# A change to a kernel

A Trainium2 kernel in raw Bass. Each change is traced through the code before it is run; then its result is given, and at the end why.

## The inputs

From the reference program:

~~~python
D_MODEL = 1024
BATCH = 1
SEQ = 256
DEPTH = 1
DEC_BATCH = 8
DEC_SEQ = 1
PAST_LEN = 2048
PAGE_SIZE = 128
C_CONF = D_MODEL
CONF_GROUPS = 16
K_CONF = 31
D_INNER = D_MODEL
SSM_HEAD_DIM = 64
N_SSM_HEADS = D_INNER // SSM_HEAD_DIM
N_SSM_GROUPS = 4
D_STATE = 128
K_SSM = 4
CHUNK = 128
CONV_DIM = D_INNER + 2 * N_SSM_GROUPS * D_STATE
D_MIX = C_CONF + D_INNER
IN_COLS = 2 * C_CONF + D_INNER + CONV_DIM + N_SSM_HEADS
N_EXPERT_GROUPS = 4
EXPERTS_PER_GROUP = 4
N_EXPERTS = N_EXPERT_GROUPS * EXPERTS_PER_GROUP
TOP_K = 2
D_FF_EXPERT = D_MODEL // 2
PLE_DIM = 256
EPS = 1e-6
kernel_name = 'hybrid_conv_ssd_hmoe_step'
~~~

The reference program's inputs, by name, type and shape:

~~~text
x_prompt: float32 [1, 256, 1024]
x_sample: float32 [8, 1, 1024]
p_prompt: float32 [1, 1, 256, 256]
p_sample: float32 [1, 8, 1, 256]
state_conf_conv: float32 [1, 8, 30, 1024]
state_ssm_conv: float32 [1, 8, 3, 2048]
state_ssm: float32 [1, 8, 16, 64, 128]
g_mix: float32 [1, 1024]
w_in: float32 [1, 1024, 5136]
conf_dw_w: float32 [1, 31, 1024]
conf_dw_b: float32 [1, 1024]
conf_ln_g: float32 [1, 1024]
conf_ln_b: float32 [1, 1024]
ssm_conv_w: float32 [1, 4, 2048]
ssm_conv_b: float32 [1, 2048]
dt_bias: float32 [1, 16]
a_log: float32 [1, 16]
d_skip: float32 [1, 16]
ssm_norm_g: float32 [1, 1024]
w_out: float32 [1, 2048, 1024]
g_ffn: float32 [1, 1024]
w_rg: float32 [1, 1024, 4]
b_rg: float32 [1, 4]
w_re: float32 [1, 1024, 16]
b_re: float32 [1, 16]
w_gate_e: float32 [1, 16, 1024, 512]
w_up_e: float32 [1, 16, 1024, 512]
w_down_e: float32 [1, 16, 512, 1024]
g_ple: float32 [1, 1024]
w_ple_gate: float32 [1, 1024, 1024]
w_ple: float32 [1, 256, 1024]
g_final: float32 [1024]
~~~

## The kernel

This version passes the check below. Parts that the changes do not touch are left out, as marked.

~~~python
from contextlib import ExitStack
import numpy as np
import concourse.bass as bass
from concourse import mybir
ALU = mybir.AluOpType
ACT = mybir.ActivationFunctionType
AX = mybir.AxisListType
F32 = mybir.dt.float32
I32 = mybir.dt.int32
P = 128
D = 1024
KD = D // P
NPR = 256
NSM = 8
T = NPR + NSM
KC = 31
KS = 4
NH = 16
HD = 64
NG = 4
NX = 16
Q = 128
NE = 16
CAP = 64
MAXQ = -(-T // CAP)
PAIRS = NE // 2
FF = 512
EPS = 1e-6
SLOT = 2048
MIXR = 4
MOER = 12
NWIN = 20
NWOUT = 8
MOE_SLOT = [8, 4, 5, 6, 7, 9, 10, 11, 0, 1, 2, 3]
W_IN_ORDER = [(c[0], int(c[1])) for c in "g0 x0 x1 g1 x2 x3 g2 g3 x4 x5 g4 g5 x6 x7 g6 g7 z0 z1 z2 z3".split()]
NEARLY = 14
AFTER_ITEM = [range(30, 31), range(31, 32), range(32, 34), range(34, 35), range(35, 37), range(37, 38), range(38, 39),
              range(39, 40)]
Z_SILU = 38
POOL_CONV = 3
NORM_BANK = [None, 4, 0, 4, 5]
AT = {ki: n for n, ki in enumerate(W_IN_ORDER)}
TOK = [(0, 128), (128, 128), (256, 8)]
PRM = {}
_at = 0
for _n, _w in (("g_mix", 8), ("conv_b", 8), ("ln_g", 8), ("ln_b", 8), ("ssm_g", 8), ("g_ffn", 8), ("g_ple", 8),
               ("g_final", 8), ("d_skip", 8), ("xconv_b", 16), ("conv_w", 8 * KC), ("xconv_w", 16 * KS)):
    PRM[_n] = (_at, _w)
    _at += _w
NPRM = _at
def build(nc, xT, pT, w_in, w_dt, w_out, w_moe, w_router, b_router, w_pleg, w_ple, params, hparams,
          conf_s, ssm_s, state_s, yT, conf_p_out, ssm_p_out, h_p_out, conf_s_out, ssm_s_out, h_s_out):
    with ExitStack() as ctx:
        def sb(name, shape, dt=F32):
            return ctx.enter_context(nc.sbuf_tensor(name, shape, dt))
        def sem(name):
            return ctx.enter_context(nc.semaphore(name))
# ... lines 58 to 66 left out
        warm = sb("warm", [P, 12])
        glu = sb("glu", [P, KD, KC - 1 + NPR])
        cat = sb("cat", [P, 2 * KD, T])
        xraw = sb("xraw", [P, NX, KS - 1 + NPR])
        xraw_s = sb("xraw_s", [P, NX, KS, NSM])
        xbc = sb("xbc", [P, NX, T])
        btok = sb("btok", [P, 2, NG, P])
        hst = sb("hst", [P, D])
# ... lines 75 to 80 left out
        hp = sb("hp", [NH, 2])
        hs = sb("hs", [NH, 6, T])
        htok = sb("htok", [P, 6, NH])
        chd = sb("chd", [P, KD, 16])
# ... lines 85 to 88 left out
        outer = scratch[:, 8192:10240].rearrange("p (q b n) -> p q b n", q=2, b=NSM)
        glu_s = scratch[:, 10240:12224].rearrange("p (j k b) -> p j k b", j=KD, k=KC)
        pr_s = xraw_s[:, :, :, :].rearrange("p a b c -> p (a b c)")
        part = outer[:, :, :, :].rearrange("p q b n -> p q (b n)")
# ... lines 93 to 111 left out
        before = c0[:, 896:1024]
        ones = c0[:, 1024:1152]
        r0 = mexp[:, :, :, :].rearrange("p a b c -> p (a b c)")
        def small(at, n):
            return r0[:, at:at + 3 * n].rearrange("p (t n) -> p t n", t=3)
# ... lines 117 to 137 left out
        ps = ctx.enter_context(nc.psum_tensor("ps", [P, 8, 512], F32))
        XT = [2, 3, 5, 6]
        BC = [4, 7]
        SC = [7, 2, 1]
        SC_N = [3, 3, 2]
        def par(name, i=0, n=None):
            a, w = PRM[name]
            return prm[:, a + i:a + i + (1 if n is None else n)]
# ... lines 146 to 159 left out
        dve_self = sem("dve_self")
        pool_self = sem("pool_self")
        conv_done = sem("conv_done")
        conv_s_done = sem("conv_s_done")
        xconv_done = sem("xconv_done")
        xbc_ready = sem("xbc_ready")
        ln_mean = sem("ln_mean")
# ... lines 167 to 171 left out
        a_out_ready = sem("a_out_ready")
        dt_act = sem("dt_act")
        dt_dve = sem("dt_dve")
        hrow_ready = sem("hrow_ready")
        htok_psum = sem("htok_psum")
        htok_ready = sem("htok_ready")
# ... lines 178 to 260 left out
            def read(n):
                if n < NWIN:
                    sp.wait_ge(proj_ready, 2 * n + 2)
                elif n < NWIN + NWOUT // 2:
                    sp.wait_ge(out_used, n - NWIN + 1)
                else:
                    sp.wait_ge(o_psum, 2 * (n - NWIN - NWOUT // 2) + 2)
# ... lines 268 to 311 left out
        def _(pool):
# ... lines 313 to 317 left out
            g.memset(eps[:, :], EPS)
            g.memset(glu[:, :, 0:KC - 1], 0.0)
            g.memset(xraw[:, :, 0:KS - 1], 0.0).then_inc(pool_self, 1)
            pool.wait_ge(pool_self, 1)
            g.affine_select(out=ident[:, :], in_=ident[:, :], compare_op=ALU.not_equal, fill=1.0, base=0,
                            pattern=[[-1, P]], channel_multiplier=1)
            g.affine_select(out=causal[:, :], in_=causal[:, :], compare_op=ALU.is_ge, fill=0.0, base=0,
                            pattern=[[1, P]], channel_multiplier=-1).then_inc(consts, 1)
            pool.dma_start(glu_s[:, :, 0:KC - 1, :], conf_s).then_inc(in_cs, 16)
            pool.dma_start(xraw_s[:, :, 0:KS - 1, :], ssm_s).then_inc(in_ss, 16)
            pool.dma_start(state, state_s).then_inc(in_st, 16)
            def new_states(i):
                pool.wait_ge(outer_ready, i + 1)
                g.tensor_tensor(state[:, i], state[:, i], outer[:, i % 2], ALU.add).then_inc(snew_ready, 1)
                pool.wait_ge(snew_ready, i + 1)
                pool.dma_start(h_s_out[:, i], state[:, i]).then_inc(out_h_s, 16)
            def add_part(q):
                n = min(4, KC - 4 * q) * NPR
                pool.wait_ge(part_ready, q + 1)
                if q > 1:
                    pool.wait_ge(part_used, q - 1)
                g.tensor_tensor(part_sum[:, 0:n], part_sum[:, 0:n], part[:, q % 2, 0:n], ALU.add).then_inc(part_used, 1)
            pool.wait_ge(in_cs, 16)
            for j in range(KD):
                pool.wait_ge(proj_evac, 2 * AT["g", j] + 2)
                g.tensor_tensor(glu[:, j, KC - 1:], asg[:, 0, j % 2, 0:NPR], asg[:, 1, j % 2, 0:NPR], ALU.mult)
                g.tensor_tensor(glu_s[:, j, KC - 1, :], asg[:, 0, j % 2, NPR:T], asg[:, 1, j % 2, NPR:T],
                                ALU.mult).then_inc(glu_ready, 1)
                for q in {POOL_CONV: (1, 2, 3), POOL_CONV + 1: (4,), POOL_CONV + 2: (5, 6, 7)}.get(j, ()):
# ... lines 347 to 386 left out
        def _(act):
            a = nc.scalar
            n_self = [0]
            def link(ins):
                n_self[0] += 1
                ins.then_inc(act_self, 1)
                act.wait_ge(act_self, n_self[0])
# ... lines 394 to 397 left out
            def load_table(func):
                a.activation(warm[:, n_warm[0]:n_warm[0] + 1], eps[:, 0:1], func)
                n_warm[0] += 1
            def square(i, c, out):
                a.activation(out[:, c, :], h[:, c, :], ACT.Square).then_inc(sq_ready, 1)
            def root(i, out=None):
                act.wait_ge(stat_ready, i)
                o = ps[:, NORM_BANK[i], 0:T]
                link(a.activation(o, o, ACT.Ln, bias=eps[:, 0:1]))
                a.activation(o if out is None else out, o, ACT.Exp, scale=-0.5).then_inc(rs_ready, 1)
# ... lines 408 to 414 left out
            act.wait_ge(in_h, 16)
            a.activation(hs[:, 0, :], ps[0:NH, 7, 0:T], ACT.Identity, bias=hp[:, 0:1]).then_inc(dt_act, 1)
            act.wait_ge(dt_act, 1)
            a.activation(hs[:, 1, :], hs[:, 0, :], ACT.Abs).then_inc(dt_act, 1)
            act.wait_ge(dt_act, 2)
            a.activation(hs[:, 1, :], hs[:, 1, :], ACT.Exp, scale=-1.0).then_inc(dt_act, 1)
            a.activation(hp[:, 1:2], hp[:, 1:2], ACT.Exp).then_inc(dt_act, 1)
            def evacuate(n):
                kind, i = W_IN_ORDER[n // 2]
# ... lines 424 to 436 left out
            def products(q):
                act.wait_ge(glu_ready, POOL_CONV + 1)
                act.wait_ge(in_prm, 16)
                if q >= 3:
                    act.wait_ge(part_used, q - 2)
                for k in range(4 * q, min(4 * q + 4, KC)):
                    dst = part[:, q % 2] if q else part_sum
                    src, w = glu[:, POOL_CONV, k:k + NPR], par("conv_w", POOL_CONV * KC + k)
                    out = dst[:, (k - 4 * q) * NPR:(k - 4 * q + 1) * NPR]
                    if k == 0:
# ... lines 447 to 452 left out
            for s in range(NEARLY):
# ... lines 454 to 457 left out
                if s == 5:
                    act.wait_ge(dt_dve, 1)
                    for c in range(2):
                        a.activation(hs[:, 4, c * Q:(c + 1) * Q], hs[:, 3, c * Q:(c + 1) * Q], ACT.Exp, scale=-1.0,
                                     bias=hs[:, 3, (c + 1) * Q - 1:(c + 1) * Q])
                    a.activation(hs[:, 4, NPR:T], hs[:, 5, NPR:T], ACT.Exp).then_inc(dt_act, 1)
            def exp_of(i):
                act.wait_ge(dif_ready, i + 1)
                a.activation(mexp[:, i % 2, :, :], mexp[:, i % 2, :, :], ACT.Exp).then_inc(exp_ready, 1)
            def exp_carry(i):
                if i > NG:
                    act.wait_ge(y_psum, i)
                a.activation(ea[:, :, :], ps[:, BC[i % 2], :].rearrange("p (r n) -> p r n", r=4), ACT.Exp)\
                    .then_inc(ea_ready, 1)
# ... lines 472 to 484 left out
            def keep_c(gr):
                act.wait_ge(cbc_psum, gr + 1)
                if gr >= 2:
                    act.wait_ge(y_s_ready, 2 * gr - 2)
                a.activation(cbc[:, gr % 2].rearrange("p (a b) n -> p a (b n)", a=2), ps[:, 2:4, :], ACT.Copy)\
                    .then_inc(cbc_ready, 1)
            for m in range(0, NX, 2):
                act.wait_ge(xconv_done, m // 2 + 1)
                a.activation(xbc[:, m:m + 2, 0:NPR], xbc[:, m:m + 2, 0:NPR], ACT.Silu).then_inc(xbc_ready, 1)
            evacuate(2 * NEARLY)
            evacuate(2 * NEARLY + 1)
            for c in range(2):
                act.wait_ge(btok_psum, c + 1)
                a.activation(btok[:, c, :, :], ps[:, BC[c], :].rearrange("p (g n) -> p g n", g=NG), ACT.Copy)\
                    .then_inc(btok_ready, 1)
            act.wait_ge(xconv_done, NX // 2 + 1)
            a.activation(xbc[:, :, NPR:T], xbc[:, :, NPR:T], ACT.Silu).then_inc(xbc_ready, 1)
            exp_of(0)
# ... lines 503 to 553 left out
            for j in range(KD):
                act.wait_ge(pw_psum, j + 1)
                a.activation(pw[:, j, :], ps[:, 7 * (j % 2), 0:T], ACT.Copy).then_inc(pw_ready, 1)
            load_table(ACT.Silu)
            act.wait_ge(xg_psum, 1)
            a.activation(xg.rearrange("p (b c) n -> p b (c n)", b=2), ps[:, 5:7, :], ACT.Copy).then_inc(xg_ready, 1)
            act.wait_ge(routes, 1)
            end = act.value_load(nsteps[0:1, 1:2], min_val=PAIRS + 1, max_val=PAIRS * MAXQ + 1)
            steps = act.value_load(nsteps[0:1, 0:1], min_val=PAIRS, max_val=PAIRS * MAXQ)
            last_adds = act.value_load(nsteps[0:1, 2:3], min_val=3 * PAIRS - 1, max_val=3 * PAIRS * MAXQ - 1)
            with act.Fori(1, end) as step:
                act.wait_ge(gate_done, step)
                a.activation(silu_e, ps[:, 0, :], ACT.Silu).then_inc(silu_ready, 1)
                act.wait_ge(hidt_psum, step)
                a.activation(hidt, ps[:, 2, :].rearrange("p (k n) -> p k n", k=4), ACT.Copy).then_inc(hidt_ready, 1)
                act.wait_ge(xg_psum, step + 1)
                a.activation(xg.rearrange("p (b c) n -> p b (c n)", b=2), ps[:, 5:7, :], ACT.Copy).then_inc(xg_ready, 1)
                for o in range(2):
                    act.wait_ge(y_done[o], step)
                    a.activation(ysb[:, 4 * o:4 * o + 4].rearrange("p c n -> p (c n)"), ps[:, 3 + o, :], ACT.Copy)\
                        .then_inc(ytok_ready[o], 1)
            load_table(ACT.Ln)
            for c in range(KD):
                act.wait_ge(sc_added[c % 3], (last_adds if c % 3 < 2 else 2 * steps) + c // 3)
                square(3, c, cat)
            root(3, rs_gate)
            load_table(ACT.Sigmoid)
            for j in range(KD):
                act.wait_ge(gate_scaled, j + 1)
                a.activation(sg[:, j % 4, :], sg[:, j % 4, :], ACT.Sigmoid).then_inc(gate_sig, 1)
                if j == KD - 1:
                    load_table(ACT.Ln)
                if j:
                    act.wait_ge(h_ple, j)
                    square(4, j - 1, cat)
            act.wait_ge(h_ple, KD)
            square(4, KD - 1, cat)
            root(4)
        @block.tensor
        def _(pe):
            mm = nc.tensor.matmul
            tr = nc.tensor.transpose
            def mean_of(x, bank, w, n0=0, n=KD):
                for k in range(n):
                    ins = mm(ps[:, bank, 0:T], w[:, :], x[:, n0 + k, 0:T], start=(k == 0), stop=(k == n - 1))
                return ins
            def mean_square(i, x, c):
                pe.wait_ge(sq_ready, KD * (i - 1) + c + 1)
                ins = mm(ps[:, NORM_BANK[i], 0:T], mean_k[:, :], x[:, c, :], start=(c == 0), stop=(c == KD - 1))
                if c == KD - 1:
                    ins.then_inc(stat_ready, 1)
            pe.wait_ge(consts, 1)
            for c in range(KD):
                mean_square(1, cat, c)
            pe.wait_ge(in_dt, 16)
            for k in range(KD):
                pe.wait_ge(u_ready, k + 1)
                ins = mm(ps[0:NH, 7, 0:T], wdt[:, k, :], u[:, k, :], start=(k == 0), stop=(k == KD - 1))
            ins.then_inc(dt_ready, 1)
            def project(n):
                s, q = divmod(n, 2)
                if q == 0:
                    pe.wait_ge(mix_loaded[s % MIXR], 16 * (s // MIXR + 1))
                wv = ring[:, s % MIXR, :].rearrange("p (k n) -> p k n", k=KD)
                if n >= 4:
                    pe.wait_ge(proj_evac, n - 3 if s <= NEARLY else n - 1)
                for k in range(KD):
                    ins = mm(ps[:, n % (4 if s < NEARLY else 2), 0:T], wv[:, k, q * P:(q + 1) * P], u[:, k, :],
                             start=(k == 0), stop=(k == KD - 1))
                ins.then_inc(proj_ready, 1)
            def spread(i):
                c, gr = divmod(i, NG)
                if i < 2:
                    pe.wait_ge(btok_ready, i + 1)
                else:
                    pe.wait_ge(dif_ready, i - 1)
                    if i - 2 >= NG:
                        pe.wait_ge(ea_ready, i - 2 - NG + 1)
                for r in range(4):
                    hd = 4 * gr + r
                    ins = mm(ps[:, BC[i % 2], r * P:(r + 1) * P], ident[0:NH, hd:hd + 1].to_broadcast([NH, P]),
                             hs[:, 3, c * Q:(c + 1) * Q], start=True, stop=True)
                ins.then_inc(bc_psum, 1)
            def item(i):
                c, gr = divmod(i, NG)
                bank = 5 + i % 2
                pe.wait_ge(m_ready, i + 1)
                if c == 1:
                    pe.wait_ge(ce_ready, gr + 1)
                if i >= 2:
                    pe.wait_ge(y_ready, i - 1)
                else:
                    pe.wait_ge(cb_ready, i + 1)
                for r in range(4):
                    hd = 4 * gr + r
                    q = (r % 2) * HD
                    o = ps[q:q + HD, bank, (r // 2) * P:(r // 2 + 1) * P]
                    mm(o, xdt[:, c, hd * HD:(hd + 1) * HD], mexp[:, i % 2, r, :], start=True, stop=(c == 0))
                    if c == 1:
                        mm(o, hst[:, hd * HD:(hd + 1) * HD], ea[:, r, :], start=False, stop=True)
                mm(ps[:, bank, 256:512], btok[:, c, gr, :], xdec[:, c, gr * 256:(gr + 1) * 256],
                   start=True, stop=True).then_inc(y_psum, 1)
            def spread_rows(m, gr, out_sem):
                if m == 12:
                    pe.wait_ge(outer_ready, 2 * gr + 2)
                elif gr:
                    pe.wait_ge(cbc_ready, gr)
                else:
                    pe.wait_ge(xtok_ready, 4)
                    pe.wait_ge(xbc_ready, NX // 2 + 1)
                for b in range(NSM):
                    ins = mm(ps[:, 2 + b // 4, (b % 4) * P:(b % 4 + 1) * P],
                             xbc[:, m + gr, NPR + b:NPR + b + 1].to_broadcast([P, P]), ident[:, :], start=True, stop=True)
                ins.then_inc(out_sem, 1)
            for n in range(2 * NEARLY):
                project(n)
            pe.wait_ge(hrow_ready, 1)
            for v, row in enumerate((2, 1, 0)):
                for c in range(2):
                    ins = tr(ps[:, 7, (2 * v + c) * NH:(2 * v + c + 1) * NH], hs[:, row, c * Q:(c + 1) * Q],
                             ident[0:NH, 0:NH])
            for hd in range(NH):
                j, q = hd // 2, HD * (hd % 2)
                ins = mm(ps[q:q + HD, 7, P + 16 * j:P + 16 * j + 16], ident[0:NH, hd:hd + 1].to_broadcast([NH, HD]),
                         hs[:, 2:6:2, NPR:T], start=True, stop=True)
            ins.then_inc(htok_psum, 1)
            project(2 * NEARLY)
            project(2 * NEARLY + 1)
            pe.wait_ge(proj_evac, 2 * NEARLY)
            for c in range(2):
                for hf in range(2):
                    for j in range(4):
                        if c == 0:
                            pe.wait_ge(xbc_ready, (4 * hf + j) // 2 + 1)
                        ins = tr(ps[:, XT[2 * c + hf], j * P:(j + 1) * P], xbc[:, 4 * hf + j, c * Q:(c + 1) * Q],
                                 ident[:, :])
                    ins.then_inc(xtok_psum, 1)
            pe.wait_ge(xbc_ready, NX // 2)
            for c in range(2):
                if c == 1:
                    pe.wait_ge(htok_ready, 1)
                for gr in range(NG):
                    ins = tr(ps[:, BC[c], gr * P:(gr + 1) * P], xbc[:, 8 + gr, c * Q:(c + 1) * Q], ident[:, :])
                ins.then_inc(btok_psum, 1)
            for c in range(2):
                pe.wait_ge(xtok_ready, 3 + c)
                for gr in range(NG):
                    ins = mm(ps[:, 5 + c, gr * P:(gr + 1) * P], xbc[:, 8 + gr, c * Q:(c + 1) * Q],
                             xbc[:, 12 + gr, c * Q:(c + 1) * Q], start=True, stop=True)
                ins.then_inc(cb_psum, 1)
            spread(0)
            spread(1)
            for i in range(2 * NG):
                item(i)
                if i + 2 < 2 * NG:
                    spread(i + 2)
                if i % 2 == 0:
                    spread_rows(8, i // 2, bbc_psum)
                for n in AFTER_ITEM[i]:
                    project(n)
                if i % 2:
                    spread_rows(12, i // 2, cbc_psum)
            pe.wait_ge(conv_done, KD - 1)
            pe.wait_ge(pconv_done, 1)
            pe.wait_ge(conv_s_done, KD)
            pe.wait_ge(ea_ready, NG)
            pe.wait_ge(dif_ready, 2 * NG)
            mean_of(cat, 7, mean_k).then_inc(ln_mean, 1)
            pe.wait_ge(cbc_ready, NG)
            pe.wait_ge(y_ready, 2 * NG)
            pe.wait_ge(hp_done, NG)
            for gr in range(NG):
                pe.wait_ge(gsq_ready, gr + 1)
                mean_of(u, 3 + gr, mean_g, n0=2 * gr, n=2).then_inc(gstat, 1)
            def w_out_half(n, hf):
                s = NWIN + 4 * hf + n // 2
                pe.wait_ge(mix_loaded[s % MIXR], 16 * (s // MIXR + 1))
                wv = ring[:, s % MIXR, :].rearrange("p (k n) -> p k n", k=KD)
                for k in range(KD):
                    if n == 0:
                        pe.wait_ge(a_out_ready if hf else m_out_ready, k + 1)
                    ins = mm(ps[:, n, 0:T], wv[:, k, (n % 2) * P:(n % 2 + 1) * P], cat[:, 8 * (1 - hf) + k, :],
                             start=(hf == 0 and k == 0), stop=(hf == 1 and k == KD - 1))
                    if k == KD - 1 and n % 2 and hf == 0:
                        ins.then_inc(out_used, 1)
                return ins
            pe.wait_ge(proj_evac, 2 * NWIN)
            for n in range(KD):
                if n == KD - 1:
                    pe.wait_ge(ln_n, 4)
                w_out_half(n, 0)
                if n == 2:
                    pe.wait_ge(ln_sq, 1)
                    mean_of(glu, 7, mean_k).then_inc(ln_var, 1)
            for n in range(KD + 2):
                if n < KD:
                    w_out_half(n, 1).then_inc(o_psum, 1)
                if n >= 2:
                    mean_square(2, sq2, n - 2)
            pe.wait_ge(in_wr, 32)
            for k in range(KD):
                pe.wait_ge(u_ready, KD + k + 1)
                ins = mm(ps[0:20, 7, 0:T], wr[:, k, :], u[:, k, :], start=(k == 0), stop=(k == KD - 1))
            ins.then_inc(log_psum, 1)
            pe.wait_ge(logf_ready, 1)
            for t, (t0, tn) in enumerate(TOK):
                ins = tr(ps[0:tn, 6, 64 + 20 * t:84 + 20 * t], logit_f[:, t0:t0 + tn], ident[0:20, 0:20])
            ins.then_inc(logt_psum, 1)
            for t, (t0, tn) in enumerate(TOK):
                if t == 2:
                    pe.wait_ge(u_ready, 2 * KD)
                for j in range(KD):
                    ins = tr(ps[0:tn, 2 * t + j // 4, (j % 4) * P:(j % 4 + 1) * P], u[:, j, t0:t0 + tn], ident[:, :])
                ins.then_inc(utok_psum, 1)
            pe.wait_ge(assigned, 1)
            pe.wait_ge(consts, 2)
            for t, (t0, tn) in enumerate(TOK):
                for v in range(t + 1):
                    vn = TOK[v][1]
                    ins = mm(ps[0:tn, 6, 16 * t:16 * t + 16], (before if v == t else ones)[0:vn, 0:tn],
                             a12[0:vn, v, :], start=(v == 0), stop=(v == t))
            for v, (_, vn) in enumerate(TOK):
                ins = mm(ps[:, 6, 48:64], ones[0:vn, :], a12[0:vn, v, :], start=(v == 0), stop=(v == 2))
            ins.then_inc(pos_psum, 1)
            def gather(c0, c1):
                for c in range(c0, c1):
                    for t, (_, tn) in enumerate(TOK):
                        ins = mm(ps[:, 5 + c // 4, (c % 4) * P:(c % 4 + 1) * P], utok[0:tn, t, c * P:(c + 1) * P],
                                 sel[0:tn, t, :], start=(t == 0), stop=(t == 2))
                if c1 == KD:
                    ins.then_inc(xg_psum, 1)
            pe.wait_ge(in_p, 16 * 3)
            pe.wait_ge(assigned, 1)
            pe.wait_ge(utok_ready, 1)
            for j in range(KD):
                if j >= 2:
                    pe.wait_ge(pw_ready, j - 1)
                for k in range(2):
                    ins = mm(ps[:, 7 * (j % 2), 0:T], w_ple_k[k][:, j * P:(j + 1) * P], pt[:, k, :], start=(k == 0),
                             stop=(k == 1))
                ins.then_inc(pw_psum, 1)
            pe.wait_ge(utok_ready, 2)
            pe.wait_ge(utok_last, 1)
            pe.wait_ge(sel_ready, 1)
            gather(0, KD)
            pe.wait_ge(routes, 1)
            end = pe.value_load(nsteps[0:1, 1:2], min_val=PAIRS + 1, max_val=PAIRS * MAXQ + 1)
            steps = pe.value_load(nsteps[0:1, 0:1], min_val=PAIRS, max_val=PAIRS * MAXQ)
            with pe.Fori(1, end) as step:
                pe.wait_ge(xg_ready, step)
                pe.wait_ge(pw_ready, KD)
                pe.wait_ge(selt_ready, step)
                for gu in range(2):
                    if gu == 1:
                        pe.wait_ge(sc_added[2], 2 * step - 1)
                    for hf in range(2):
                        for k in range(4):
                            for e in range(2):
                                j = 4 * gu + 2 * hf + e
                                if k == 0:
                                    pe.wait_ge(moe_loaded[j], 16 * step)
# ... lines 815 to 849 left out
                for c in range(KD):
                    q = c % 3
                    if c % 4 == 0:
                        pe.wait_ge(ytok_ready[c // 4], step)
                    pe.wait_ge(sc_added[q], SC_N[q] * step - SC_N[q] + 1 + c // 3)
                    mm(ps[:, SC[q], 0:T], ysb[:, c, :], selt, start=True, stop=True).then_inc(sc_psum[q], 1)
            pe.wait_ge(ytok_ready[1], steps)
            for q in range(3):
                pe.wait_ge(sc_added[q], SC_N[q] * steps + 1)
            for j in range(KD):
                pe.wait_ge(ple_loaded[j // 2], 16)
                if j >= 4:
                    pe.wait_ge(gate_scaled, j - 3)
                wv = ring[:, MOE_SLOT[j // 2], :].rearrange("p (k n) -> p k n", k=KD)
                for k in range(KD):
                    pe.wait_ge(u_ready, 2 * KD + k + 1)
                    ins = mm(ps[:, j % 4, 0:T], wv[:, k, (j % 2) * P:(j % 2 + 1) * P], u[:, k, :],
                             start=(k == 0), stop=(k == KD - 1))
                ins.then_inc(gate_psum, 1)
                if j == 0:
                    for c in range(KD):
                        mean_square(3, cat, c)
                if j >= 3:
                    mean_square(4, cat, j - 3)
            for c in range(KD - 3, KD):
                mean_square(4, cat, c)
        @block.vector
        def _(dve):
            v = nc.vector
            n_self = [0]
            def link(ins):
                n_self[0] += 1
                ins.then_inc(dve_self, 1)
                dve.wait_ge(dve_self, n_self[0])
            def mark(ins):
                n_self[0] += 1
                ins.then_inc(dve_self, 1)
                return n_self[0]
            def normed(out, gain, i, out_sem):
                rs = ps[:, NORM_BANK[i], 0:T]
                dve.wait_ge(rs_ready, i)
                for j in range(KD):
                    v.scalar_tensor_tensor(out=out[:, j, :], in0=h[:, j, :], scalar=par(gain, j), in1=rs,
                                           op0=ALU.mult, op1=ALU.mult).then_inc(out_sem, 1)
            dve.wait_ge(in_prm, 16)
            dve.wait_ge(in_x[0], 16)
            dve.wait_ge(in_x[1], 16)
            normed(u, "g_mix", 1, u_ready)
            X, E, DT, ACS, DEC, A = range(6)
            dve.wait_ge(dt_act, 4)
            link(v.tensor_scalar(hs[:, A, :], hs[:, E, :], 2.0, None, ALU.add))
            link(v.reciprocal(hs[:, A, :], hs[:, A, :]))
            link(v.tensor_tensor(hs[:, E, :], hs[:, E, :], hs[:, A, :], ALU.mult))
            link(v.tensor_tensor(hs[:, A, :], hs[:, E, :], hs[:, E, :], ALU.mult))
            link(v.tensor_scalar(hs[:, DT, :], hs[:, A, :], 1.0 / 17, None, ALU.mult))
            for k in range(15, 1, -2):
                link(v.scalar_tensor_tensor(out=hs[:, DT, :], in0=hs[:, DT, :], scalar=1.0 / k, in1=hs[:, A, :],
                                            op0=ALU.add, op1=ALU.mult))
            link(v.scalar_tensor_tensor(out=hs[:, DT, :], in0=hs[:, DT, :], scalar=1.0, in1=hs[:, E, :],
                                        op0=ALU.add, op1=ALU.mult))
            link(v.tensor_scalar(hs[:, X, :], hs[:, X, :], 0.0, None, ALU.max))
            link(v.scalar_tensor_tensor(out=hs[:, DT, :], in0=hs[:, DT, :], scalar=2.0, in1=hs[:, X, :],
                                        op0=ALU.mult, op1=ALU.add))
            link(v.tensor_scalar(hs[:, A, :], hs[:, DT, :], hp[:, 1:2], -1.0, ALU.mult, ALU.mult))
            dve.wait_ge(consts, 1)
            link(v.tensor_scalar(hs[:, X, 0:Q], hs[:, A, 0:Q], 0.0, 1.0, ALU.mult, ALU.add))
            for c in range(2):
                ins = v.tensor_tensor_scan(hs[:, ACS, c * Q:(c + 1) * Q], hs[:, X, 0:Q], hs[:, A, c * Q:(c + 1) * Q],
                                           0.0, ALU.mult, ALU.add)
            ins.then_inc(dt_dve, 1)
            dve.wait_ge(dt_dve, 1)
            v.tensor_scalar(hs[:, X, 0:NPR], hs[:, ACS, 0:NPR], -1.0, None, ALU.mult)
            def decode_conv_x():
                dve.wait_ge(in_ss, 16)
                pr = cbm[:, 0, 0:2, :].rearrange("p a (m k b) -> p (a m) k b", m=4, k=KS)
                xw = par("xconv_w", 0, NX * KS).rearrange("p (m k) -> p m k", m=NX)
                for m in (0, 8):
                    link(v.tensor_tensor(pr, xraw_s[:, m:m + 8], xw[:, m:m + 8].unsqueeze(3).to_broadcast([P, 8, KS, NSM]),
                                         ALU.mult))
                    link(v.tensor_reduce(xbc[:, m:m + 8, NPR:T], pr.rearrange("p m k b -> p m b k"), AX.X, ALU.add))
                v.tensor_tensor(xbc[:, :, NPR:T], xbc[:, :, NPR:T],
                                par("xconv_b", 0, NX).unsqueeze(2).to_broadcast([P, NX, NSM]), ALU.add)\
                    .then_inc(xconv_done, 1)
            cw = par("conv_w", 0, KD * KC)
            def decode_conv(j):
                dve.wait_ge(glu_ready, j + 1)
                pr = pr_s[:, 0:KC * NSM].rearrange("p (k b) -> p k b", k=KC)
                link(v.tensor_tensor(pr, glu_s[:, j], cw[:, j * KC:(j + 1) * KC].unsqueeze(2).to_broadcast([P, KC, NSM]),
                                     ALU.mult))
                link(v.tensor_reduce(cat[:, j, NPR:T], pr.rearrange("p k b -> p b k"), AX.X, ALU.add))
                v.tensor_scalar(cat[:, j, NPR:T], cat[:, j, NPR:T], par("conv_b", j), None, ALU.add)\
                    .then_inc(conv_s_done, 1)
            def conv_x(m):
                dve.wait_ge(proj_evac, 2 * AT["x", m // 2] + 2)
                if m:
                    dve.wait_ge(xconv_done, m // 2)
                at = [0, 0]
                for k in range(KS):
                    for q in range(2):
                        src, w = xraw[:, m + q, k:k + NPR], par("xconv_w", (m + q) * KS + k)
                        acc = ps[:, 5 + q, 0:NPR]
                        if k == 0:
                            at[q] = mark(v.tensor_scalar(acc, src, w, par("xconv_b", m + q), ALU.mult, ALU.add))
                            continue
                        dve.wait_ge(dve_self, at[q])
                        ins = v.scalar_tensor_tensor(out=xbc[:, m + q, 0:NPR] if k == KS - 1 else acc, in0=src,
                                                     scalar=w, in1=acc, op0=ALU.mult, op1=ALU.add)
                        if k < KS - 1:
                            at[q] = mark(ins)
                ins.then_inc(xconv_done, 1)
            at_tap = [0, 0]
            def conv(j, k0, k1):
                if k0 == 0:
                    dve.wait_ge(glu_ready, j + 1)
                    if j:
                        dve.wait_ge(conv_done, j - (j > POOL_CONV))
                for k in range(k0, k1):
                    src, w, q = glu[:, j, k:k + NPR], par("conv_w", j * KC + k), k % 2
                    acc = prod[:, :] if q else cat[:, j, 0:NPR]
                    if k < 2:
                        ins = v.tensor_scalar(acc, src, w, None if q else par("conv_b", j), ALU.mult,
                                              *(() if q else (ALU.add,)))
                    else:
                        dve.wait_ge(dve_self, at_tap[q])
                        ins = v.scalar_tensor_tensor(out=acc, in0=src, scalar=w, in1=acc, op0=ALU.mult, op1=ALU.add)
                    at_tap[q] = mark(ins)
                if k1 == KC:
                    dve.wait_ge(dve_self, at_tap[0])
                    v.tensor_tensor(cat[:, j, 0:NPR], cat[:, j, 0:NPR], prod[:, :], ALU.add).then_inc(conv_done, 1)
            for q, j in enumerate((0, 1, 2, 4)):
                conv(j, 0, KC)
                if j == 4:
                    conv(5, 0, KC)
                conv_x(4 * q)
                conv_x(4 * q + 2)
            dve.wait_ge(dt_act, 5)
            v.tensor_tensor(hs[:, E, 0:NPR], hs[:, DT, 0:NPR], hs[:, DEC, 0:NPR], ALU.mult).then_inc(hrow_ready, 1)
            decode_conv_x()
            dve.wait_ge(htok_psum, 1)
            v.tensor_copy(chd[:, :, :], ps[:, 7, P:2 * P].rearrange("p (j n) -> p j n", j=KD))
            v.tensor_copy(htok[:, :, :], ps[:, 7, 0:6 * NH].rearrange("p (v n) -> p v n", v=6)).then_inc(htok_ready, 1)
            dve.wait_ge(htok_ready, 1)
            dve.wait_ge(out_ssm_p, 16)
            dve.wait_ge(xconv_done, NX // 2 + 1)
            for i in range(4):
                c, hf = divmod(i, 2)
                dve.wait_ge(xtok_psum, i + 1)
                src = ps[:, XT[i], :].rearrange("p (h d) -> p h d", h=8)
                for dst, row in ((xdt, c), (xdec, 2 + c)):
                    ins = v.tensor_tensor(dst[:, c, hf * 512:(hf + 1) * 512].rearrange("p (h d) -> p h d", h=8), src,
                                          htok[:, row, hf * 8:hf * 8 + 8].unsqueeze(2).to_broadcast([P, 8, HD]), ALU.mult)
                ins.then_inc(xtok_ready, 1)
            for c in range(2):
                dve.wait_ge(cb_psum, c + 1)
                v.tensor_tensor(cbm[:, c, :, :], ps[:, 5 + c, :].rearrange("p (g n) -> p g n", g=NG),
                                causal.unsqueeze(1).to_broadcast([P, NG, P]), ALU.mult).then_inc(cb_ready, 1)
            dve.wait_ge(cb_ready, 2)
            def spread_done(i):
                c, gr = divmod(i, NG)
                dve.wait_ge(exp_ready, i + 1)
                v.tensor_tensor(mexp[:, i % 2, :, :], mexp[:, i % 2, :, :],
                                cbm[:, c, gr, :].unsqueeze(1).to_broadcast([P, 4, P]), ALU.mult).then_inc(m_ready, 1)
                if c == 1:
                    dve.wait_ge(ea_ready, gr + 1)
                    link(v.tensor_copy(cdec[:, :], ea[:, :, P - 1]))
                    v.tensor_tensor(ea[:, :, :], ea[:, :, :],
                                    xbc[:, 12 + gr, Q:2 * Q].unsqueeze(1).to_broadcast([P, 4, P]), ALU.mult)\
                        .then_inc(ce_ready, 1)
            def take(i):
                c, gr = divmod(i, NG)
                bank = 5 + i % 2
                dve.wait_ge(y_psum, i + 1)
                cols = slice(gr * 256, (gr + 1) * 256)
                if c == 0:
                    v.tensor_copy(hst[:, cols], ps[:, bank, 256:512]).then_inc(st_ready, 1)
                else:
                    hv = hst[:, cols].rearrange("p (r d) -> p r d", r=4)
                    link(v.tensor_tensor(hv, hv, cdec[:, :].unsqueeze(2).to_broadcast([P, 4, HD]), ALU.mult))
                    v.tensor_tensor(hst[:, cols], hst[:, cols], ps[:, bank, 256:512], ALU.add).then_inc(hp_done, 1)
                for jj in range(2):
                    j = 2 * gr + jj
                    ins = v.scalar_tensor_tensor(out=cat[:, 8 + j, c * Q:(c + 1) * Q], in0=xbc[:, j, c * Q:(c + 1) * Q],
                                                 scalar=par("d_skip", j), in1=ps[:, bank, jj * P:(jj + 1) * P],
                                                 op0=ALU.mult, op1=ALU.add)
                ins.then_inc(y_ready, 1)
            def difference(i):
                c, gr = divmod(i, NG)
                dve.wait_ge(bc_psum, i + 1)
                if i >= 2:
                    dve.wait_ge(y_psum, i - 1)
                for r in range(4):
                    hd = 4 * gr + r
                    ins = v.tensor_scalar(mexp[:, i % 2, r, :], ps[:, BC[i % 2], r * P:(r + 1) * P],
                                          htok[:, 4 + c, hd:hd + 1], 0.0, ALU.add, ALU.min)
                ins.then_inc(dif_ready, 1)
            def decode(i):
                dve.wait_ge(snew_ready, i + 1)
                dve.wait_ge(cbc_ready, i // 2 + 1)
                for b in range(NSM):
                    if b > 1:
                        dve.wait_ge(ttr_done, NSM * i + b - 1)
                    v.tensor_tensor_reduce(out=pr_s[:, 256 + P * (b % 2):256 + P * (b % 2 + 1)], in0=state[:, i, b, :],
                                           in1=cbc[:, i // 2 % 2, b, :], scale=1.0, scalar=0.0,
                                           op0=ALU.mult, op1=ALU.add, accum_out=cat[:, 8 + i, NPR + b:NPR + b + 1])\
                        .then_inc(ttr_done, 1)
                dve.wait_ge(ttr_done, NSM * (i + 1))
                v.scalar_tensor_tensor(out=cat[:, 8 + i, NPR:T], in0=xbc[:, i, NPR:T], scalar=par("d_skip", i),
                                       in1=cat[:, 8 + i, NPR:T], op0=ALU.mult, op1=ALU.add).then_inc(y_s_ready, 1)
            dve.wait_ge(xbc_ready, NX // 2 + 1)
            v.tensor_tensor(dtx[:, :, :], xbc[:, 0:KD, NPR:T], chd[:, :, 0:8], ALU.mult).then_inc(dtx_ready, 1)
            difference(0)
            for i in range(2 * NG):
                j = 6 + i // 4
                cuts = [min(8 * (i % 4) + d, KC) for d in (0, 4, 8)]
                if i == NG:
                    dve.wait_ge(st_ready, NG)
                if i + 1 < 2 * NG:
                    difference(i + 1)
                conv(j, cuts[0], cuts[1])
                spread_done(i)
                conv(j, cuts[1], cuts[2])
                take(i)
                if i == 0:
                    dve.wait_ge(out_ssm_s, 16)
                decode_conv(i)
                dve.wait_ge(conv_s_done, i + 1)
                if i >= 2:
                    decode(i - 2)
            def gate_y(gr):
                dve.wait_ge(y_s_ready, 2 * gr + 2)
                v.tensor_tensor(cat[:, 8 + 2 * gr:10 + 2 * gr, :], cat[:, 8 + 2 * gr:10 + 2 * gr, :],
                                zs[:, 2 * gr:2 * gr + 2, :], ALU.mult).then_inc(ycat_ready, 1)
            dve.wait_ge(proj_evac, 2 * NWIN)
            dve.wait_ge(z_ready, 1)
            dve.wait_ge(y_ready, 2 * NG)
            for gr in range(3):
                gate_y(gr)
            decode(6)
            decode(7)
            gate_y(3)
            dve.wait_ge(ln_mean, 1)
            v.tensor_tensor(cat[:, 0:8, :], cat[:, 0:8, :],
                            ps[:, 7, 0:T].unsqueeze(1).to_broadcast([P, KD, T]), ALU.subtract).then_inc(ln_xc, 1)
            for gr in range(NG):
                dve.wait_ge(g_root, gr + 1)
                for j in (2 * gr, 2 * gr + 1):
                    v.scalar_tensor_tensor(out=cat[:, 8 + j, :], in0=cat[:, 8 + j, :], scalar=par("ssm_g", j),
                                           in1=ps[:, 3 + gr, 0:T], op0=ALU.mult, op1=ALU.mult).then_inc(m_out_ready, 1)
            dve.wait_ge(ln_root, 1)
            for j in range(0, KD, 2):
                v.tensor_tensor(cat[:, j:j + 2, :], cat[:, j:j + 2, :],
                                ps[:, 7, 0:T].unsqueeze(1).to_broadcast([P, 2, T]), ALU.mult).then_inc(ln_n, 1)
            for n in range(KD):
                dve.wait_ge(o_psum, n + 1)
                v.tensor_tensor(h[:, n, :], h[:, n, :], ps[:, n, 0:T], ALU.add).then_inc(o_added, 1)
            dve.wait_ge(o_added, KD)
            normed(u, "g_ffn", 2, u_ready)
            dve.wait_ge(consts, 2)
            dve.wait_ge(in_wr, 32)
            dve.wait_ge(log_psum, 1)
            v.tensor_scalar(logit_f, ps[0:20, 7, 0:T], br, None, ALU.add).then_inc(logf_ready, 1)
            dve.wait_ge(logt_psum, 1)
            v.tensor_copy(logit[:, 0:2, :], ps[:, 6, 64:104].rearrange("p (t n) -> p t n", t=2))
            link(v.tensor_copy(logit[0:NSM, 2, :], ps[0:NSM, 6, 104:124]))
            b4 = lambda x: x.to_broadcast([P, 3, 4])
            i4 = iota4.unsqueeze(1).to_broadcast([P, 3, 4])
            link(v.tensor_reduce(gmax, logit[:, :, 0:4], AX.X, ALU.max))
            v.tensor_tensor(gd, logit[:, :, 0:4], b4(gmax), ALU.subtract).then_inc(r_dve, 1)
            dve.wait_ge(r_dve, 1)
            def first_of(d, c, low, onehot):
                link(v.tensor_scalar(c, d, 0.0, -8.0, ALU.is_ge, ALU.mult))
                link(v.tensor_tensor(c, c, i4, ALU.add))
                link(v.tensor_reduce(low, c, AX.X, ALU.min))
                link(v.tensor_tensor(onehot, c, b4(low), ALU.is_equal))
# ... lines 1124 to 1171 left out
            def make_sel():
                for t in range(3):
                    ins = v.tensor_scalar(sel[:, t, :], iota_s, gs1[:, t, :], None, ALU.is_equal)
                return ins
            def add_sel():
                for t in range(3):
                    ins = v.scalar_tensor_tensor(out=sel[:, t, :], in0=iota_s, scalar=gs2[:, t, :], in1=sel[:, t, :],
                                                 op0=ALU.is_equal, op1=ALU.add)
                return ins
# ... lines 1181 to 1224 left out
            def scale_gate(j):
                dve.wait_ge(gate_psum, j + 1)
                v.tensor_tensor(sg[:, j % 4, :], ps[:, j % 4, 0:T], rs_gate, ALU.mult)\
                    .then_inc(gate_scaled, 1)
# ... lines 1229 to 1240 left out
def _layout(x):
    f = lambda a: np.asarray(a)
    def feat(a, n):
        a = f(a)
        return np.moveaxis(a.reshape(a.shape[:-1] + (n, P)), (-1, -2), (0, 1))
    def slots(w, k, n):
        w = f(w)
        return w.reshape(k, P, w.shape[1] // n, n).transpose(2, 1, 0, 3).reshape(-1, P, k * n)
# ... lines 1249 to 1261 left out
    ar = {
# ... lines 1263 to 1274 left out
        "conf_s": feat(f(x["state_conf_conv"])[0].transpose(1, 0, 2), KD),
        "ssm_s": feat(f(x["state_ssm_conv"])[0].transpose(1, 0, 2), NX),
        "state_s": f(x["state_ssm"])[0].reshape(NSM, KD, P, P).transpose(2, 1, 0, 3),
    }
    return {k: np.ascontiguousarray(v) for k, v in ar.items()}
_OUTS = [("yT", (P, KD, T)), ("conf_p_out", (P, KD, KC - 1)), ("ssm_p_out", (P, NX, KS - 1)), ("h_p_out", (P, D)),
         ("conf_s_out", (P, KD, KC - 1, NSM)), ("ssm_s_out", (P, NX, KS - 1, NSM)), ("h_s_out", (P, KD, NSM, P))]
def kernel(**inputs):
    import concourse.bacc as _bacc
# ... lines 1284 to 1286 left out
    for name, a in _layout(inputs).items():
        arrays[f"in_{name}"] = a
        args[name] = nc.dram_tensor(f"in_{name}", a.shape, F32, kind="ExternalInput").ap()
    for name, shape in _OUTS:
        args[name] = nc.dram_tensor(f"out_{name}", shape, F32, kind="ExternalOutput").ap()
# ... lines 1292 to 1295 left out
    return (
        y[:NPR].reshape(1, NPR, D),
        y[NPR:].reshape(NSM, 1, D),
        o["conf_p_out"].transpose(2, 1, 0).reshape(1, 1, KC - 1, D),
        o["ssm_p_out"].transpose(2, 1, 0).reshape(1, 1, KS - 1, NX * P),
        o["h_p_out"].reshape(P, NH, HD).transpose(1, 2, 0).reshape(1, 1, NH, HD, P),
        o["conf_s_out"].transpose(3, 2, 1, 0).reshape(1, NSM, KC - 1, D),
        o["ssm_s_out"].transpose(3, 2, 1, 0).reshape(1, NSM, KS - 1, NX * P),
        o["h_s_out"].transpose(2, 1, 0, 3).reshape(1, NSM, NH, HD, P),
    )
~~~

## The check

Each version is built for the chip and then run in the instruction-level simulator with its race detector on. The run must end, and the outputs must be finite and agree with the reference within bounds. A version can fail by a data race, a semaphore race, a deadlock, NaN or inf, wrong values, a read of memory that it has not written, or a refusal by the build. The simulator fills memory that was never written with NaN and refuses most reads of bytes that still belong to an earlier tile. The race detector takes semaphore waits and drains, with what follows from them, as order. Queue order serves between TensorE's matmuls and transposes, except in the row-tile case below; on another engine it does not order a compute instruction's write after an earlier compute instruction's read, whatever the distance. It also counts as data races, when nothing orders them, two engines on one PSUM bank and 32-partition quadrant, reads included; two matmuls from different row tiles of one tiling mode into one bank and quadrant; and two Pool instructions in which different Q7 cores both read or both write the same 16 partitions, the cores being counted from each operand's start partition. A wait on an engine's compute instruction covers its earlier compute instructions. Most reads of SBUF or PSUM bytes last written under another tensor's name are refused, padding included.

## Change 1, to the kernel above

~~~diff
--- before.py
+++ after.py
@@ -977,13 +977,15 @@
                     dve.wait_ge(dve_self, at_tap[0])
                     v.tensor_tensor(cat[:, j, 0:NPR], cat[:, j, 0:NPR], prod[:, :], ALU.add).then_inc(conv_done, 1)
             for q, j in enumerate((0, 1, 2, 4)):
+                if j == 4:
+                    dve.wait_ge(dt_act, 5)
+                    v.tensor_tensor(hs[:, E, 0:NPR], hs[:, DT, 0:NPR], hs[:, DEC, 0:NPR], ALU.mult).then_inc(hrow_ready, 1)
                 conv(j, 0, KC)
                 if j == 4:
-                    conv(5, 0, KC)
+                    conv(5, 0, 16)
                 conv_x(4 * q)
                 conv_x(4 * q + 2)
-            dve.wait_ge(dt_act, 5)
-            v.tensor_tensor(hs[:, E, 0:NPR], hs[:, DT, 0:NPR], hs[:, DEC, 0:NPR], ALU.mult).then_inc(hrow_ready, 1)
+            conv(5, 16, KC)
             decode_conv_x()
             dve.wait_ge(htok_psum, 1)
             v.tensor_copy(chd[:, :, :], ps[:, 7, P:2 * P].rearrange("p (j n) -> p j n", j=KD))
~~~

### Trace

1. The hunks, in order.
   - Before `conv(4, 0, KC)`, in the fourth trip (q=3), `dve.wait_ge(dt_act, 5)` and the product into `hs[:, E, 0:NPR]` with `hrow_ready` +1 are added.
   - `conv(5, 0, KC)` becomes `conv(5, 0, 16)`. It touches `cat[:, 5]`, `prod`, `dve_self` and `at_tap`.
   - The old `dt_act` wait and product after the loop are removed. `conv(5, 16, KC)` takes their place, ahead of `decode_conv_x()`.

2. Can the moved `dt_act` wait block? The increments are Identity 1, Abs 2, Exp 3, the `hp` Exp 4, and 5 at `s == 5` in ACT's `NEARLY` loop. ACT waits there for `dt_dve` 1, which the Vector queue sets before any conv. By q=3 the queue has passed `conv_x(10)`, which waits for `proj_evac` 2*9+2 = 20. That is item 9 of the order, later than s=5. The fifth increment therefore needs nothing from behind the new wait, and there is no deadlock.

3. Are the operands of the moved product ready, and is its output free? DT is linked earlier on the Vector engine and confirmed by `dt_dve`. DEC is ACT's row 4, covered by `dt_act` 5. Row E was last read by linked Vector instructions. PE's reader, `tr(... hs[:, row, ...])` for rows 2, 1, 0, waits for `hrow_ready` 1, and a wait on a compute instruction covers the engine's earlier compute instructions, row X included. The operands close.

4. Does splitting conv(5) break its chains? The taps alternate `cat[:, 5]` (even) and `prod` (odd). After k=15, `at_tap` holds the marks of taps 14 and 15. `conv_x` keeps its own `at`; its marks raise the same `n_self`, so the values stay monotone. k=16 then waits for `at_tap[0]`, k=17 for `at_tap[1]`, and k=30 ends the even chain before the final add. `conv_x` touches `xraw`, `xbc` and banks 5 and 6, never `prod`. `conv_done` is 4 before conv(5), matching 5-1, and 5 before conv(6), matching 6-1. The split closes.

5. What did `hrow_ready` order besides the `hs` rows? PE runs `project(0..27)`, then `pe.wait_ge(hrow_ready, 1)`, then fills bank 7. Bank 7's previous user is the dt projection, read by ACT's Identity, which came before `dt_act` 5. Bank 7 closes.

6. Next on PE are `project(28)` and `project(29)`. With s=14 they use banks 0 and 1 and wait for `proj_evac` 25 and 26. Then comes `pe.wait_ge(proj_evac, 28)`. The transposes follow, with `XT = [2, 3, 5, 6]`:
   - c=0 goes to banks 2 and 3 and waits for `xbc_ready` 1 to 4.
   - c=1 goes to banks 5 and 6 with no wait of its own.

7. Who else uses banks 5 and 6 then? `conv_x` has `acc = ps[:, 5 + q, 0:NPR]`, written at k=0 and read at k=1 to 3 by the Vector engine. In the old order all eight calls, m=0 to 14, came before the `hrow_ready` increment. Now m=0 to 10 come before it, while `conv_x(12)` and `conv_x(14)` come after it.

8. Does some other wait put the c=1 transposes after those two calls? `xbc_ready` 4 comes from the Silu at m=6, after `xconv_done` 4, which means `conv_x(6)`. Calls 12 and 14 raise `xconv_done` to 7 and 8, and the Silus that follow them give `xbc_ready` 7 and 8. PE's `pe.wait_ge(xbc_ready, NX // 2)` for 8 stands only after the transposes.

9. Could `proj_evac` 28 carry the order through the partly unseen `evacuate`? `conv_x(14)` itself waits for `proj_evac` 2*13+2 = 28. The increment that PE awaits must therefore exist before `conv_x(14)` can start, so it cannot depend on `conv_x(14)` finishing. ACT's `evacuate(28)` and `evacuate(29)` come after all the Silus, but PE's wait at 28 does not need them. Nothing orders the two.

10. The reverse order, `conv_x` after the transposes, is also missing: the Vector engine's first `xtok_psum` wait comes after the loop. So PE writes `ps[:, 5, 0:512]` and `ps[:, 6, 0:512]` while `conv_x(14)` writes and reads columns 0 to 255 of the same banks on all partitions. The Trainium skill's PSUM page states that two engines on one bank and quadrant at once raise a collision, and the hardware does not arbitrate. Here the bytes overlap as well.

11. Remaining places. `decode_conv_x` still follows every `conv_x`, so `xconv_done` 9 keeps its place. `cbm` and `xraw_s` are not reached earlier. `htok_psum` may come sooner, and its reader waits for it.

12. Weighing: waits, operands and split accumulators all hold. The one fault is the lost order between the last `conv_x` calls and PE's transposes into banks 5 and 6. It exists on every schedule, because no chain links them. Wrong values could follow from the overwritten accumulators or transposes, but the detector should report the unordered access first. Forecast: a data race on PSUM.

Verdict before the run: it fails with a data race (chance of passing: 4 in 100).

### Result

The version failed with a data race.

~~~text
PsumBankConflict: PSUM bank conflict (core 0): PE WRITE(ps) and the earlier DVE READ(ps) both use PSUM bank 5, partitions 0-31, and nothing orders them: the earlier instruction is DVE instruction #236 and engine PE is only synchronized with DVE instructions through #173.
Prior Instruction I-2881 : DVE TensorScalarPtr wait:S[dve_self]>=204 out=[dt.float32@xbc_set+3696:[[4224, 128], [1, 256]]] in=[dt.float32@xraw_set+3629:[[4144, 128], [1, 256]], dt.float32@prm_set+395:[[400, 128], [1, 1]], dt.float32@ps_set+2560:[[4096, 128], [1, 256]]] op0=AluOpType.mult reverse0=False op1=AluOpType.add reverse1=False apply_transpose=False is_tensor_scalar_addr=False is_scalar_tensor_tensor=True is_tensor_tensor_scan=False negate_second_output=False 
Current Instruction I-1432 :  PE Matmult out=[dt.float32@ps_set+2560:[[4096, 128], [1, 128]]] in=[dt.float32@ident_set:[[128, 128], [1, 128]], dt.float32@xbc_set+128:[[4224, 128], [1, 128]]] start_tensor_calc=True stop_tensor_calc=True is_transpose=True tile_size=(128, 128) tile_position=(0, 0) 
~~~

## Trying a fix

Steps 7 to 10 found this fault. DVE #236 reads bank 5 at offset 2560 for `xbc[:, 14, 0:NPR]` (3696 = 14*264), the end of `conv_x(14)`; PE's c=1 transpose writes that bank, synchronized only through #173. PE must await `xconv_done` 8 there, which covers banks 5 and 6; the early product stays.

~~~diff
--- before.py
+++ after.py
@@ -682,4 +682,6 @@
             pe.wait_ge(proj_evac, 2 * NEARLY)
             for c in range(2):
+                if c == 1:
+                    pe.wait_ge(xconv_done, NX // 2)
                 for hf in range(2):
                     for j in range(4):
~~~

The eighth `xconv_done` increment ends `conv_x(14)`, and the wait covers earlier Vector instructions, so both banks are free. It needs `proj_evac` 28, which PE has already passed, so no cycle forms. The ninth increment, in `decode_conv_x`, follows the eighth on the Vector queue through linked waits, as for ACT's existing wait for 8. A left-out user of an order that `hrow_ready` once carried is the remaining risk, and a small one. Chance of passing: 93 in 100.

The patched version passed the check.

The pass confirms that the added wait for `xconv_done` 8 orders both banks and blocks nothing; the patched version was not run on a chip. It cures the fault and keeps the early product and the split of conv(5). It gives up the overlap of the c=1 transposes with the last two `conv_x` calls, while c=0 can still overlap them. The printed lines show no other place to mend.

## Why change 1 failed

By the check's stated rule, a wait on an engine's compute instruction covers its earlier compute instructions and not its later ones. The passing kernel kept the `hrow_ready` product behind all eight `conv_x` calls, so PE's wait for it also protected the c=1 transposes, which have no wait of their own.

The fault could also show on a chip: the Trainium skill's PSUM page says that colliding engines raise an error and corrupt data. The transposes could also overwrite live accumulators.

The trace in hindsight. The forecast of a data race on PSUM was right. Steps 7 to 9 decided it, and they hold on recounting. Step 9 touches the partly left-out `evacuate` but argues from the printed wait of `conv_x(14)` instead. The result names only bank 5; bank 6, which the trace also named, is likely the same fault and is covered by the same added wait. The patched version runs the moved product and the split conv(5) together and passes, which agrees with steps 2 to 4, though no run tested either hunk alone.

To carry over. When an instruction that raises a semaphore is moved earlier on its queue, list every earlier-queued instruction its waiters relied on, including users of PSUM banks that the waiting engine reuses later without a wait of its own.
